# Modulated transformer block with attention, state-space mixing and a squared-ReLU MLP

A Trainium2 kernel in Tile, and a series of changes to it. Each change is traced through the code, then its result is given.

The kernel streams weight tiles of [128, 1024] through the "wraw" slots, splits each into a rounded part on ScalarE and a remainder on VectorE, and multiplies them on TensorE into PSUM banks of tag "mm" (five slots) and "ax" (three slots). The input projection runs in the segments of `SEGS`; partial sums leave a bank through ScalarE copies and return later as seeds. Side work such as the modulation vectors, the state-space tables and the attention sits in named lanes, and `step()` pops lane jobs by a credit after each streamed weight tile. Places of idle SBUF tiles are lent to `raw()` up to a given tile count. Tile inserts the semaphores and slot waits, while `after()` and `hot()` only shape the order of instructions.

## The inputs

The reference program's inputs, by name, type and shape:

~~~text
x: float32 [1, 256, 2048]
c: float32 [1, 2048]
rel_bias: float32 [32, 8]
w_ada: float32 [1, 2048, 12288]
b_ada: float32 [1, 12288]
norm_mix_g: float32 [1, 2048]
w_in: float32 [1, 2048, 8192]
ssm_a_re: float32 [1, 64, 64]
ssm_a_im: float32 [1, 64, 64]
ssm_log_dt: float32 [1, 64]
ssm_b_re: float32 [1, 64, 64, 16]
ssm_b_im: float32 [1, 64, 64, 16]
ssm_c_re: float32 [1, 64, 16, 64]
ssm_c_im: float32 [1, 64, 16, 64]
ssm_d: float32 [1, 1024]
w_glu: float32 [1, 1024, 1024]
b_glu: float32 [1, 1024]
w_proj_ssm: float32 [1, 1024, 2048]
w_proj_attn: float32 [1, 1024, 2048]
w_out: float32 [1, 2048, 2048]
norm_mlp_g: float32 [1, 2048]
w_ff1: float32 [1, 2048, 8192]
w_ff2: float32 [1, 8192, 2048]
norm_final_g: float32 [2048]
~~~

## The kernel

This version passes the check below. Parts that the changes do not touch are left out, as marked.

~~~python
import math
from itertools import chain as chain_
from contextlib import ExitStack, nullcontext
import numpy as np
import concourse.bacc as bacc
import concourse.bass as bass
import concourse.tile as tile
from concourse import mybir
from concourse.bass_utils import run_bass_kernel_spmd as _run
from concourse.masks import make_identity
F32 = mybir.dt.float32
F32R = mybir.dt.float32r
I32 = mybir.dt.int32
AF = mybir.ActivationFunctionType
OP = mybir.AluOpType
AX = mybir.AxisListType
P = 128
S = 256
D = 2048
KT = D // P
DFF = 8192
H = 8
EPS = 1e-6
NEG = -1e30
MAGIC = 12582912.0
# ... lines 26 to 33 left out
GELU_A = math.sqrt(0.044715)
GELU_B = math.sqrt(2.0 / math.pi)
VL = 383
OFF = 300
HOT = 4000
# ... lines 39 to 41 left out
SC = 0.0
NS = 2
SL = 3
# ... lines 45 to 49 left out
RSA = 1.0
RS1 = .12
RS2 = .6
SEGS = ((2, 0, 2), (3, 0, 4), (4, 0, 4), (0, 2, 6), (1, 2, 6), (2, 2, 8), (3, 4, 8), (4, 4, 10), (0, 6, 10),
        (1, 6, 12), (2, 8, 12), (3, 8, 14), (4, 10, 16), (3, 14, 16), (0, 10, 16), (1, 12, 16), (2, 12, 16))
XP = ((0, 4), (4, 8), (8, 12), (12, 14), (14, 16))
RAT = 1.5
RSS = .43
RPA = .55
RWO = .62
RM = .55
NP = 4
NB = 10
VTT = 126
TW = 9
def _bucket_onehot():
    d = np.arange(256)
    nf = np.maximum(d, 1).astype(np.float32)
    large = 16 + (np.log(nf / np.float32(16)) / np.float32(math.log(8.0)) * np.float32(16)).astype(np.int32)
    b = np.where(d < 16, d, np.minimum(large, 31))
    oh = np.zeros((32, VL), np.float32)
    oh[b, 255 - d] = 1.0
    return oh
class Kern:
    def __init__(self, ctx, tc, a, out):
        self.tc, self.nc, self.a, self.out = tc, tc.nc, a, out
        e = ctx.enter_context
        self.cp = e(tc.tile_pool(name="cp", bufs=1))
        self.big = e(tc.tile_pool(name="big", bufs=1))
        self.wp = e(tc.tile_pool(name="wp", bufs=3))
        self.ps = e(tc.tile_pool(name="ps", bufs=1, space=bass.MemoryType.PSUM))
        self.dr = e(tc.tile_pool(name="dr", bufs=1, space=bass.MemoryType.DRAM))
        self.lanes = {}
        self.early = True
        self.sown = self.seed = None
        self.pool8 = None
        self.last = self.gate = self.hgate = self.agate = None
        self.gates = []
        self.done = []
        self.ring = [None] * 7
        self.tiles = 0
    def hot(self):
        return self.tc.high_priority(offset=HOT)
    def bank(self, name):
        return self.ps.tile([P, 512], F32, name=name, tag="mm", bufs=5)
# ... lines 95 to 100 left out
    def aux(self, name):
        return self.ps.tile([P, 512], F32, name=name, tag="ax", bufs=3)
    def tmp(self, name):
        return self.bank(name) if self.early else self.aux(name)
    def slot(self, tag, shape, dt=F32, name=None):
        return self.big.tile(shape, dt, name=name or tag, tag=tag, bufs=1)
    def a2(self, name):
        self.ahl = self.slot("AHL", [P, KT, 2, S], F32R, name=name)
        self.ah, self.al = self.ahl[:, :, 0, :], self.ahl[:, :, 1, :]
    def after(self, ins=None):
        return self.tc.issue_after(ins.ins) if ins else nullcontext()
    def pin(self, ins):
        return self.tc.keep_in_program_order(ins)
    def lane(self, name, jobs, rate, credit=0.0):
        self.lanes[name] = [list(jobs), rate, credit]
    def step(self):
        for ln in list(self.lanes.values()):
            ln[2] = min(ln[2] + ln[1], 3.0)
            while ln[0] and ln[2] >= 1.0:
                ln[2] -= 1.0
                ln[0].pop(0)()
    def flush(self, *names):
        for n in names or list(self.lanes):
            while self.lanes[n][0]:
                self.lanes[n][0].pop(0)()
    def raw(self):
        while True:
            e = self.ring.pop(0)
            if e is None:
                self.ring.append(e)
                return self.wp.tile([P, 1024], F32, name="wraw", tag="wraw", bufs=7)
            if self.tiles < e[1]:
                self.ring.append(e)
                return e[0]
    def lend(self, home, until):
        self.ring.append((home, until))
    def lend_x(self, kt, until):
        self.lend(self.x[:, kt:kt + 4, :].rearrange("p k s -> p (k s)"), until)
    def load(self, src, kt, c0):
        w = self.raw()
# ... lines 141 to 144 left out
    def split(self, hi, lo, src):
        with self.after(self.hgate):
            h = self.nc.scalar.copy(hi, src)
        with self.after(self.gate):
            s = self.nc.vector.tensor_sub(lo, src, hi.bitcast(F32))
        self.done.append((s, h))
        return s
    def stream(self, src, kts, c0, homes=None):
        if kts is None:
            tiles = c0
        else:
            tiles = [(kt, c0) for kt in kts] if isinstance(c0, int) else [(kt, c) for kt in kts for c in c0]
        for n, (kt, c) in enumerate(tiles):
            with self.tc.high_priority(offset=OFF):
                w = self.load(src, kt, c)
                if homes and n in homes:
                    hi, lo = homes[n]()
                else:
                    hi = self.wp.tile([P, 1024], F32R, name="whi", tag="whi", bufs=4)
                    lo = self.wp.tile([P, 1024], F32R, name="wlo", tag="wlo", bufs=4)
                self.gate, self.hgate = self.gates.pop(0) if self.gates else (None, None)
                self.split(hi, lo, w)
                self.gate = self.hgate = None
            yield kt, hi, lo
            self.step()
    def seeded(self, name, seeds):
        if self.sown:
            banks, self.sown = self.sown, None
            return banks
        banks = self.four(name)
        for bank, (old, view) in zip(banks, seeds or ()):
            with self.hot():
                self.seed = self.nc.scalar.copy(view(bank), old)
        return banks
    def tile_t(self, banks, hi, lo, xh, xl, first, last, turn=None, blks=range(8)):
        nc = self.nc
        for blk in blks:
# ... lines 182 to 186 left out
            self.mm = nc.tensor.matmul(o, lo[:, c], xh, start=False, stop=last, skip_group_check=True)
    def gemm_t(self, src, kts, c0, xh, xl, koff=0, mid=None, seeds=None, pre=None, units=None):
        banks = self.seeded("pt", seeds)
        n = len(kts)
# ... lines 191 to 195 left out
        return banks
    def gemm_2(self, src, kts, c0s, xh, xl, pre):
        banks = [[self.bank(f"pt{b}") for b in range(4)], [self.aux(f"pu{b}") for b in range(3)]]
        for i, (kt, hi, lo) in enumerate(self.stream(src, kts, c0s)):
# ... lines 200 to 208 left out
    def stream2(self, src, kts, c0):
        for k0 in kts[::2]:
            with self.tc.high_priority(offset=OFF):
                w = self.wp.tile([P, 1024], F32, name="wraw", tag="wraw", bufs=7)
# ... lines 213 to 215 left out
                hi = self.wp.tile([P, 1024], F32R, name="whi", tag="whi", bufs=4)
                lo = self.wp.tile([P, 1024], F32R, name="wlo", tag="wlo", bufs=4)
# ... lines 218 to 222 left out
    def gemm_w(self, src, kts, c0, x2):
# ... lines 224 to 235 left out
        return banks
    def homes(self, at, tags):
        st, out = {}, {}
        def pair(tag, j, n):
# ... lines 240 to 247 left out
        return out
    def gemm_h(self, src, kts, c0, xh, xl, homes, tail, side=3, turns=((), ())):
        nc = self.nc
        banks = [self.bank(f"pn{b}") for b in range(4)]
# ... lines 252 to 277 left out
        yield banks
    def gemm_e(self, src, kts, c0, xh, xl, homes, koff):
        nc = self.nc
        n = len(kts)
# ... lines 282 to 301 left out
        yield then
    def tile_n(self, banks, hi, lo, kt, first, last, turn=None):
        nc = self.nc
        for t in range(2):
            tk = slice(t * P, (t + 1) * P)
            for s in range(2):
# ... lines 308 to 311 left out
                self.mm = nc.tensor.matmul(o, self.ah[:, kt, tk], lo[:, c], start=False, stop=last,
                                           skip_group_check=True)
    def gemm_n(self, src, kts, c0, xh, xl, koff=0, tail=1, seeds=None, pre=None, mid=None):
        nc = self.nc
        banks = self.seeded("pn", seeds)
        n = len(kts)
        held, prev = [], None
        for i, unit in enumerate(self.stream(src, kts, c0)):
            u = (i,) + unit
            held.append(u)
            turn = pre(unit[0]) if pre else None
            if mid and i == n // 2:
                mid()
            for t in range(2):
                if t and n - tail <= i < n - 1:
                    continue
                tk = slice(t * P, (t + 1) * P)
                for s in range(2):
                    o = banks[t * 2 + s]
                    c = slice(s * 512, (s + 1) * 512)
                    for q, kt, hi, lo in held if t else [u]:
                        kx = kt - koff
                        with self.after(prev if tail > 1 and i == n - 1 and t + s else turn):
                            nc.tensor.matmul(o, xh[:, kx, tk], hi[:, c], start=q == 0 and not seeds, stop=False,
                                             skip_group_check=bool(seeds))
                            nc.tensor.matmul(o, xl[:, kx, tk], hi[:, c], start=False, stop=False,
                                             skip_group_check=bool(seeds))
                            self.mm = last = nc.tensor.matmul(o, xh[:, kx, tk], lo[:, c], start=False, stop=q == n - 1,
                                                              skip_group_check=bool(seeds))
                    prev = last
                if t:
                    held = []
        return banks
    def wide(self, *tags):
        out = []
        for tag in tags:
            n = {"VT": 4, "QT": 4}.get(tag, 2)
            t = self.slot(tag, [P, n, 1024], name="w" + tag)
            out += [t[:, i] for i in range(n)]
        return out
    def ada_one(self, kt, bank, dones, turns, behind=None):
# ... lines 353 to 355 left out
        for j in (1, 0):
            for i in range(2):
                w = own.pop(0) if own else self.wp.tile([P, 1024], F32, name="wraw", tag="wraw", bufs=7)
# ... lines 359 to 377 left out
    def ada_two(self, dones):
        nc = self.nc
        st = {}
        own = self.wide("VT", "QT")
        self.vt = own[:4]
        def load(j, i):
            w = st[j, i] = own.pop(0)
            with self.after(self.last):
                self.last = nc.sync.dma_start(w, self.a["wa1"][j, i])
        def total(j, i):
            w = st.pop((j, i)).rearrange("p (k n) -> p k n", k=4)
            if i == 0 and j == 1:
                st["p"] = self.bank("adap")
            p = st["p"][:, 0:256]
            with self.after(self.mm):
                for k in range(4):
                    q = 32 * k
                    self.adap = nc.tensor.matmul(p[q:q + 32, :], self.cz[:, 4 * i + k, :], w[:, k, :], start=i == 0,
                                                 stop=i == 3, tile_position=(0, q), skip_group_check=True)
            if i == 3:
                acc = self.s4[:, 768 + 256 * j:1024 + 256 * j]
                with self.hot():
                    self.scopy = nc.scalar.copy(acc, p)
            return self.adap
        def finish(j):
            acc = self.s4[:, 768 + 256 * j:1024 + 256 * j]
            pc = st["p"][:, 256 + 2 * j:258 + 2 * j]
            for k in range(2):
                with self.after(self.mm):
                    self.adap = nc.tensor.matmul(pc[:, k:k + 1], acc[:, k * P:(k + 1) * P], self.ones[:, 0:1],
                                                 start=True, stop=True, skip_group_check=True)
            dones[1 - j](pc)
            return self.adap
        return [(j, i) for j in (1, 0) for i in range(4)], load, total, finish
    def ada_job(self, vec, k0, n, done):
        nc, v = self.nc, self.nc.vector
        pc = self.cp.tile([P, 2 * n], F32, name="pc", tag=f"pc{n}", bufs=3)
        st = {}
        def load(i):
            w = st[i] = self.raw()
            r0 = vec * D + (k0 + i // 2) * P
            with self.after(self.last):
                ld = nc.sync.dma_start(w, self.a["wat"][r0:r0 + P, (i % 2) * 1024:(i % 2 + 1) * 1024])
            if self.early:
                self.last = ld
        def total(i):
            w = st.pop(i)
            with self.after(self.agate or self.done[-1][0]):
                v.scalar_tensor_tensor(w, w, 1.0, self.cb[:, (i % 2) * 1024:(i % 2 + 1) * 1024], op0=OP.mult,
                                       op1=OP.mult, accum_out=pc[:, i:i + 1])
            if i == 2 * n - 1:
                s = self.cp.tile([P, n], F32, name="pcs", tag=f"pcs{n}", bufs=2)
                v.tensor_add(s, pc[:, 0::2], pc[:, 1::2])
                done(s)
        return [(lambda i=i: load(i), lambda i=i: total(i)) for i in range(2 * n)]
    def ahead(self, units):
        def job(i):
            if i < len(units):
                units[i][0]()
            if i:
                units[i - 1][1]()
        return [lambda i=i: job(i) for i in range(len(units) + 1)]
    def cb_part(self, i, gate=None):
        p = self.aux("adab")
        for k in range(4):
            self.nc.tensor.transpose(p[:, k * P:(k + 1) * P], self.rc[:, 4 * i + k:4 * i + k + 1].to_broadcast([P, P]),
                                     self.ident)
        with self.after(gate):
            self.nc.scalar.copy(self.cb[:, 512 * i:512 * i + 512], p)
    def ada_bcast(self, cols, dst, gate=None):
        p = self.aux("adab")
        for i in range(4):
            with self.after(gate):
                self.nc.tensor.transpose(p[:, i * P:(i + 1) * P], cols[:, i:i + 1].to_broadcast([P, P]), self.ident)
        self.nc.scalar.copy(dst, p)
    def col(self, name, n):
        return self.cp.tile([P, n], F32, name=name, tag=name)
# ... lines 455 to 482 left out
        def piece(t, c):
            with self.after(None if self.early else self.last):
                self.nc.sync.dma_start(self.x[:, t, c], self.a["x"][0, t * P:(t + 1) * P, c])
        return [lambda t=t, c=c: piece(t, slice(c, c + 1024)) for c in (0, 1024) for t in range(2)]
    def rstd(self, ss, n, name, base=None):
        nc = self.nc
        v = self.cp.tile([P, n], F32, name=name + "v", tag=name + "v")
        s = self.cp.tile([P, n], F32, name=name + "s", tag=name + "s")
        t = self.cp.tile([P, n], F32, name=name + "t", tag=name + "t")
# ... lines 492 to 532 left out
    def scale_x(self, kts):
        x = self.x[:, kts[0]:kts[-1] + 1, :]
        self.nc.vector.tensor_mul(x, x, self.R[:, None, :].to_broadcast([P, len(kts), S]))
    def make_h0(self, kt, A, B):
        nc, v = self.nc, self.nc.vector
        h = self.big.tile([P, 2, S], F32, name="htmp", tag="htmp", bufs=1)
# ... lines 539 to 543 left out
    def make_h1(self, kts, A, B):
        nc, v = self.nc, self.nc.vector
        for ks in self.pairs(kts):
            o = slice(ks[0], ks[-1] + 1)
            h = self.big.tile([P, 2, S], F32, name="htmp", tag="htmp", bufs=1)
# ... lines 549 to 554 left out
    def bias_prep(self):
# ... lines 556 to 558 left out
        rb = self.cp.tile([32, H], F32, name="rb", tag="rb")
# ... lines 560 to 566 left out
        self.scr = self.dr.tile([P, VL], F32, name="scr")
# ... lines 568 to 574 left out
    def tmp32(self, i):
        return self.tz0[:, 1024 + 32 * i:1056 + 32 * i]
# ... lines 577 to 627 left out
    def ssm_sines(self, after):
# ... lines 629 to 637 left out
        AB = self.col("AB", 128)
        A = AB.rearrange("p (c k j) -> p c k j", c=2, k=2)
# ... lines 640 to 683 left out
    def ssm_cc(self):
        self.cc = self.slot("QT", [P, 2, 32, 4, 16], name="cc")
        for i in range(2):
            self.nc.scalar.activation(self.cc[:, i, :, 0, :], self.ct[:, i], AF.Copy, scale=1.0 - 2.0 * i)
    def cmul(self, orr, oi, ar, ai, xr, xi, neg=False):
        v = self.nc.vector
        n = int(np.prod(xr.shape[2:]))
# ... lines 691 to 702 left out
    def parts(self, build, part):
        ops = []
        def job(i):
            if i == 0:
                ops.extend(build(part))
            with self.after(self.done[-1][0]):
                for op in ops[2 * i:2 * i + 2]:
                    op()
# ... lines 711 to 768 left out
    def ssm_diag(self):
        self.RT = self.slot("RT", [P, 32, 64], name="rt")
        self.nc.vector.tensor_mul(self.RT, self.id2[:, None, :].to_broadcast([P, 32, 64]),
                                  self.d2[:, :, None].to_broadcast([P, 32, 64]))
# ... lines 773 to 778 left out
    def pairs(self, kts):
        return [kts[i:i + 2] for i in range(0, len(kts), 2)]
# ... lines 781 to 788 left out
    def put_h(self, x, kts):
        self.xr = self.slot("RT", [P, 8, S], name="xr")
        for ks, p in zip(self.pairs(kts), self.make_h_t(x, kts)):
            self.nc.scalar.copy(self.xr[:, ks[0] - kts[0]:ks[-1] + 1 - kts[0], :], p.rearrange("p (k s) -> p k s", s=S))
    def make_h(self, kts, A, B):
        nc = self.nc
        for ks in self.pairs(kts):
            h = self.big.tile([P, 2, S], F32, name="htmp", tag="htmp", bufs=1)
# ... lines 797 to 801 left out
    def attn1(self, h):
# ... lines 803 to 809 left out
        st = self.cp.tile([P, 6], F32, name="ast", tag="ast", bufs=2)
# ... lines 811 to 834 left out
    def attn_jobs(self):
        def job(*fs):
            def run():
                for f, h in fs:
                    f(h)
            return run
# ... lines 841 to 853 left out
    def hop_in(self):
        self.U2 = self.slot("S4", [P, 4, 512], name="u2")
        self.hop(False, self.nc.gpsimd)
    def hop_out(self):
        self.yT = self.slot("S3", [P, 4, 8, 64], name="yT")
        self.hop(True, self.nc.gpsimd)
# ... lines 860 to 864 left out
    def ssm_table(self, b):
        nc, v = self.nc, self.nc.vector
        if b == 0:
            self.tbl = self.slot("S3", [P, 2, 2, 512], name="tbl")
        cs, sn = self.tbl[:, b % 2, 0], self.tbl[:, b % 2, 1]
        v.tensor_mul(sn.rearrange("p (k c) -> p k c", c=64), self.cvec[:, None, :].to_broadcast([P, 8, 64]),
                     self.g[:, b::4, None].to_broadcast([P, 8, 64]))
        if b < 2:
            v.tensor_scalar(cs, sn, MAGIC, MAGIC, op0=OP.add, op1=OP.subtract)
        else:
            nc.scalar.activation(cs, sn, AF.Identity, bias=self.mpos)
            nc.scalar.activation(cs, cs, AF.Identity, bias=self.mneg)
        v.tensor_sub(cs, sn, cs)
    def ssm_trigs(self, bs):
        nc = self.nc
        with self.hot():
            t = [self.tbl[:, b % 2, i] for b in bs for i in (0, 1)]
            cs, sn = t[0::2], t[1::2]
            for c, s in zip(cs, sn):
                self.pin(nc.scalar.activation(s, c, AF.Sin, scale=SIN2PI))
            for c in cs:
                self.pin(nc.scalar.activation(c, c, AF.Abs))
            for c in cs:
                self.pin(nc.scalar.activation(c, c, AF.Sin, scale=-2.0 * math.pi, bias=self.hpi))
    def ssm_trig(self, b):
        nc = self.nc
        cs, sn = self.tbl[:, b % 2, 0], self.tbl[:, b % 2, 1]
        nc.scalar.activation(sn, cs, AF.Sin, scale=SIN2PI)
        nc.scalar.activation(cs, cs, AF.Abs)
        nc.scalar.activation(cs, cs, AF.Sin, scale=-2.0 * math.pi, bias=self.hpi)
# ... lines 895 to 929 left out
    def ssm_ys(self, b):
        nc = self.nc
        p = self.aux("ys")
        for k in range(8):
            c = slice(k * 64, (k + 1) * 64)
            j = 4 * k + b
            for i in range(3):
                for h in range(2):
                    q = slice(64 * h, 64 * h + 64)
                    if i < 2:
                        nc.tensor.matmul(p[q, c], self.cc[q, i, j].rearrange("p s c -> p (s c)"),
                                         self.sri[q, b % 2, i, c], start=i == 0, stop=False)
                    else:
                        nc.tensor.matmul(p[q, c], self.RT[q, j, :], self.U2[q, b, c], start=False, stop=True)
        nc.scalar.copy(self.U2[:, b, :], p)
    def ssm_gelu(self):
        nc, v = self.nc, self.nc.vector
        for h in range(4):
            y = self.U2[:, h, :]
            t = self.big.tile([P, 512], F32, name="gt", tag="htmp", bufs=1)
            with self.after(self.done[-1][1]):
                nc.scalar.activation(t, y, AF.Square, scale=GELU_A)
            v.scalar_tensor_tensor(t, t, 1.0, y, op0=OP.add, op1=OP.mult)
            nc.scalar.activation(t, t, AF.Tanh, scale=GELU_B)
            nc.scalar.activation(t, t, AF.Identity, scale=0.5, bias=self.half)
            v.tensor_mul(y, t, y)
    def body(self):
        nc, a, v = self.nc, self.a, self.nc.vector
        with self.hot():
            self.s4 = self.slot("S4", [P, 2048], name="s4")
            self.tz0 = self.slot("T", [P, 2048], name="tz0")
            rc = self.tz0[:, 1408:1424]
            nc.sync.dma_start(rc, a["ccol"])
            self.ones = self.s4[:, 128:256]
            v.memset(self.ones, 1.0)
            self.eps = self.col("epsc", 1)
            v.memset(self.eps, EPS)
            nc.scalar.activation(self.col("dum0", 1), self.eps, AF.Silu)
            x = self.x = self.slot("X16", [P, KT, S], name="xt")
            for k0, k1 in XP:
# ... lines 970 to 981 left out
        def fin_scale(vec, A, g, k0, n):
            s = slice(k0, k0 + n)
            def f(acc):
                v.tensor_add(A[:, s], acc, self.bada[vec][:, s])
                v.scalar_tensor_tensor(A[:, s], A[:, s], 1.0, g()[:, s], op0=OP.add, op1=OP.mult)
            return f
        def fin_shift(vec, B, k0, n):
            s = slice(k0, k0 + n)
            return lambda acc: v.tensor_add(B[:, s], acc, self.bada[vec][:, s])
        def mod1(k0, n):
            return (self.ada_job(1, k0, n, fin_scale(1, A1, lambda: self.gmix, k0, n))
                    + self.ada_job(0, k0, n, fin_shift(0, B1, k0, n)))
        def mod2(ch):
            return (self.ada_job(4, 4 * ch, 4, fin_scale(4, A2, lambda: self.gmlp, 4 * ch, 4))
                    + self.ada_job(3, 4 * ch, 4, lambda acc: (fin_shift(3, B2, 4 * ch, 4)(acc), mods.add(ch))))
# ... lines 997 to 1021 left out
        def par(f):
            with self.after(self.done[-1][0]):
                f()
# ... lines 1025 to 1048 left out
        def qk_home(i):
            return [(self.qk[:, i, 2 * b:2 * b + 2, :], pair) for b in range(4)]
        def v_home():
            return [(self.v[:, b // 2, (b % 2) * 512:(b % 2 + 1) * 512], lambda p: p) for b in range(4)]
# ... lines 1053 to 1057 left out
        def g_home(part):
            if part and "p" not in gpart:
                gpart["p"] = self.slot("S4", [P, 2, 1024], name="gp")
            if not part:
                self.ga = self.slot("X16", [P, 2, 2, 1024], name="ga")
            t = gpart["p"] if part else self.ga[:, 0]
            return [(t[:, b // 2, (b % 2) * 512:(b % 2 + 1) * 512], lambda p: p) for b in range(4)]
        gpart = {}
        def evac(homes, banks, after=None):
            for (d, view), bank in zip(homes, banks):
                with self.hot(), self.after(after):
                    after = nc.scalar.copy(d, view(bank))
            return after
        held = []
        def late_evac(after):
            if held:
                return evac(*held.pop(), after=after)
        g1t = {}
        def gcol(vec, ch, acc):
            s = self.cp.tile([P, 4], F32, name="gc", tag=f"gc{ch}", bufs=1)
            v.tensor_add(s, acc, self.bada[vec][:, 4 * ch:4 * ch + 4])
            return s
        def fin_g1(ch):
            def f(acc):
                g1t[ch] = gcol(2, ch, acc)
            return f
        def g1_row(ch):
            while ch not in g1t:
                self.lanes["ada"][0].pop(0)()
            if ch == 0:
                g1t["t"] = self.slot("S4", [P, D], name="g1b")
            self.ada_bcast(g1t[ch], g1t["t"][:, ch * 512:(ch + 1) * 512])
        late = self.ahead(sum([self.ada_job(2, 4 * ch, 4, fin_g1(ch)) for ch in range(4)], [])
                          + mod2(0) + mod2(1) + mod2(2) + mod2(3))
        ready = {0, 1}
        def need(kt):
            while kt not in ready:
                self.lanes["ada"][0].pop(0)()
        cols = (1024, 2048, 3072, 0, 4096)
        begun = set()
        homes = (lambda: qk_home(0), lambda: qk_home(1), v_home, u_home, lambda: g_home(True))
        def sow(which):
            self.sown = self.seeded("pn" if which in (2, 4) else "pt", homes[which]())
            return self.seed
        def qkvu(which, k0, k1, pre=None, after=None, hold=True):
            old = homes[which]() if which in begun else None
            gemm = self.gemm_n if which in (2, 4) else self.gemm_t
            pre = pre or need
            def hook(kt):
                turn = pre(kt)
                if kt == k0 + 2:
                    c = late_evac(self.hcast if k0 == 2 and which == 0 else self.done[-1][1])
                    if after in begun and self.pool8 is not None:
                        with self.after(c):
                            self.gates = [(None, c), (None, sow(after))]
                    elif c:
                        self.gates = [(None, c)]
                return turn
            banks = gemm(win, range(k0, k1), cols[which], self.ah, self.al, seeds=old, pre=hook)
            begun.add(which)
            out = (g_home(False) if which == 4 and k1 == KT else homes[which](), banks)
            if hold:
                held.append(out)
            elif which == 4:
                swap(out, homes[3]())
            else:
                evac(*out)
        def swap(out, seeds):
            self.sown, c = [], None
            for (d, view), bank, (old, sv) in zip(*out, seeds):
                with self.hot():
                    n = self.bank("pt")
                    self.sown.append(n)
                    with self.after(c):
                        c = nc.scalar.copy(sv(n), old)
                    with self.after(c):
                        c = nc.scalar.copy(d, view(bank))
        def units_ug(pre):
            order = [(3, 0), (3, 1), (4, 0), (4, 1), (3, 2), (3, 3), (4, 2), (4, 3)]
            banks = {}
            for i, (kt, hi, lo) in enumerate(self.stream(win, None, [(kt, cols[w]) for w, kt in order])):
                w = order[i][0]
                turn = pre(kt)
                if i == 0:
                    self.gates = [(None, late_evac(turns["a"]))]
                if w not in banks:
                    banks[w] = self.four("pn" if w == 4 else "pt")
                if w == 4:
                    self.tile_n(banks[w], hi, lo, kt, kt == 0, kt == 3, turn)
                else:
                    self.tile_t(banks[w], hi, lo, self.ah[:, kt, :], self.al[:, kt, :], kt == 0, kt == 3, turn)
                if i == 7:
                    with self.after(evac(u_home(), banks[3], self.done[-1][1])):
                        self.gates = [(None, sow(0)), (None, None), (self.hsplit, None)]
            held.append((g_home(True), banks[4]))
            begun.update((3, 4))
        def fin_h(k0):
            fin = fin_shift(0, B1, k0, 2)
            def f(acc):
                fin(acc)
                with self.hot():
                    self.make_h1(range(k0, k0 + 2), A1, B1)
                self.hsplit, self.hcast = self.done[-1]
                ready.update((k0, k0 + 1))
                if k0 == 6:
                    self.lend_x(4, 52)
                if k0 == 4:
                    self.lanes["ada"][1] = R1
                if k0 == KT - 2:
                    self.lanes["ada"][1] = R3
                    self.lanes["ssm"][1] = SR2
# ... lines 1169 to 1189 left out
        def cc():
            with self.after(self.done[-1][1]):
                self.ssm_cc()
        self.lane("par", [lambda: par(self.ssm_angles), lambda: par(self.ssm_exps), lambda: None, lambda: par(self.ssm_ratio)],
# ... lines 1194 to 1196 left out
        for n, u in enumerate(SEGS):
            if n == 0:
                qkvu(*u, pre=early)
                units_ug(early)
            if n < 3:
                continue
            qkvu(*u, after=SEGS[n + 1][0] if n < NB else None, hold=n < NB)
            if n == 13:
                self.hop_in()
                self.lane("tab", [lambda: None] * 4 + [lambda: self.ssm_table(0), lambda: self.ssm_table(1),
                                                       lambda: self.ssm_trigs((0, 1))], 0.7)
            if n == NB:
                self.pool8 = None
            if n == 14:
                self.lanes["ada"][1] = R4
        self.flush("ssm", "tab")
        ga = self.ga
        self.asc = ga[:, 1, :, 0:768]
        self.yatt = self.slot("T", [P, 8, S], name="yatt")
        gb = self.slot("S1", [P, 2, 2, 1024], name="gb")
        def scan(b):
            self.ssm_scan(b)
        def table(b):
            self.ssm_table(b)
            self.ssm_trig(b)
        def lend_vt():
            for w in self.wide("VT"):
                self.lend(w, VTT)
        bgl = []
        for b in range(4):
            bgl += [lambda b=b: self.ssm_in(b), lambda b=b: scan(b)]
            if b == 3:
                bgl.insert(-1, lend_vt)
            if b:
                bgl.append(lambda b=b: self.ssm_ys(b - 1))
            if b < 2:
                bgl.append(lambda b=b: table(b + 2))
        bgl.append(lambda: self.ssm_ys(3))
        bgl.append(self.ssm_gelu)
        bgl.append(self.hop_out)
        self.lane("m", self.attn_jobs() + [self.ssm_start], RAT, -2.0)
        self.lanes["ada"][1] = RS0
        def to_ssm():
            self.flush("m")
# ... lines 1241 to 1260 left out
        def proj_attn(cg):
            return cg, self.gemm_n(a["w_proj_attn"][0], range(8), cg * 1024, yh, yl)
# ... lines 1263 to 1282 left out
        for b in range(4):
            t = sg[:, b]
            for k in range(2):
                nc.scalar.activation(t[:, k], banks[b][:, k * S:(k + 1) * S], AF.Sigmoid,
                                     bias=self.bglu[:, 2 * b + k:2 * b + k + 1])
            s = slice(2 * b, 2 * b + 2)
# ... lines 1289 to 1292 left out
        self.a2("mh")
        mh, ml = self.ah, self.al
        def merged(cg, t, c):
            p = self.aux("trm")
            for k in range(4):
                nc.tensor.transpose(p[:, k * P:(k + 1) * P], ga[:, cg, t, c * 512 + k * P:c * 512 + (k + 1) * P],
                                    self.ident)
            ks, tk = slice(cg * 8 + 4 * c, cg * 8 + 4 * c + 4), slice(t * P, (t + 1) * P)
            self.split(mh[:, ks, tk], ml[:, ks, tk], p.rearrange("p (k s) -> p k s", s=P))
        for cg in range(2):
            banks = self.gemm_n(a["w_proj_ssm"][0], range(8), cg * 1024, gg[:, 0], gg[:, 1])
            for b in range(4):
                c = slice((b % 2) * 512, (b % 2 + 1) * 512)
                d = ga[:, cg, b // 2, c]
                v.tensor_mul(d, d, banks[b])
                v.tensor_add(d, d, gb[:, cg, b // 2, c])
# ... lines 1309 to 1311 left out
        self.lane("x", self.load_x(), .25, -.5)
        self.lane("g1", [lambda ch=ch: g1_row(ch) for ch in range(4)], .25)
        self.lanes["ada"][1] = RWO
        x1 = self.x
        xs = self.slot("S1", [P, 2, D], name="xs")
        sq = self.col("sq", 8)
        for cg in range(2):
            if cg:
# ... lines 1320 to 1343 left out
            def root():
                with self.after(self.done[-1][1]):
                    nc.scalar.activation(self.col("dum1", 1), self.eps, AF.Sqrt)
# ... lines 1347 to 1352 left out
        def scale2(c, t):
            o, i_ = xs[:, t, c * 512:(c + 1) * 512], x1[:, t, c * 512:(c + 1) * 512]
            return v.tensor_scalar(o, i_, rs2[t], None, op0=OP.mult)
        scaled, roots = {}, {}
        def norm2(t, turn):
            add1(t)
            turn()
            with self.hot():
                ss = self.col(f"ss2{t}", 1)
                self.pin(v.reduce_sum(ss, sq[:, 4 * t:4 * t + 4], axis=AX.X))
                rs2[t] = self.rstd(ss, 1, f"r2{t}")
                roots[t] = self.sq_last
                scaled[t] = [scale2(c, t) for c in range(2)][0]
                trh = []
                for c in range(2):
                    trh.append(self.tmp("trh"))
                    for k in range(4):
                        kt = 4 * c + k
                        self.turned[2 * t + c] = nc.tensor.transpose(
                            trh[c][:, k * P:(k + 1) * P], xs[:, t, kt * P:(kt + 1) * P], self.ident)
            def piece(c):
                tk = slice(t * P, (t + 1) * P)
                with self.hot():
                    h = self.big.tile([P, 4, P], F32, name="htmp", tag="htmp", bufs=1)
                    for k in range(4):
                        kt = 4 * c + k
                        nc.scalar.activation(h[:, k], trh[c][:, k * P:(k + 1) * P], AF.Identity,
                                             scale=A2[:, kt:kt + 1], bias=B2[:, kt:kt + 1])
                    self.split(mh[:, 4 * c:4 * c + 4, tk], ml[:, 4 * c:4 * c + 4, tk], h)
                return self.done[-1]
            return piece
        while not mods >= {0, 1}:
            self.lanes["ada"][0].pop(0)()
        piece0 = norm2(0, lambda: None)
        h00 = piece0(0)
        next(parts)
        h01 = []
        piece1 = norm2(1, lambda: h01.append(piece0(1)))
        h01 = h01[0]
        piece1(0)
        h1 = piece1(1)[0]
        self.gates = [(None, None)] + [(scaled[0], None)] * 2 + [(scaled[0], roots[0])] * 2 + [(h01[0], h00[1])]
        self.gates += [(scaled[1], self.square), (scaled[1], roots[1])]
        g2b = self.slot("S3", [P, D], name="g2b")
        def fin_g2(ch):
            return lambda acc: self.ada_bcast(gcol(5, ch, acc), g2b[:, ch * 512:(ch + 1) * 512])
        late2 = self.ahead(sum([self.ada_job(5, 4 * ch, 4, fin_g2(ch)) for ch in range(4)], []))
        w1, w2 = a["w_ff1"][0], a["w_ff2"][0]
        ffs = {}
        def ff0(part):
            f = ffs[0] = self.slot("QT", [P, 2, 8, S], F32R, name="ff")
            self.pool8 = False
            banks = self.gemm_n(w1, range(8, KT), 0, self.ah, self.al)
            for b in range(4):
                t, s = b // 2, b % 2
                y = part[:, 2 * b:2 * b + 2].rearrange("p k s -> p (k s)")
                v.tensor_add(y, y, banks[b])
                nc.scalar.activation(y, y, AF.Relu)
                p = self.aux("trf")
                for k in range(4):
                    nc.tensor.transpose(p[:, k * P:(k + 1) * P], y[:, k * P:(k + 1) * P], self.ident)
                nc.scalar.activation(y, p, AF.Square)
                o = f[:, :, 4 * s:4 * s + 4, t * P:(t + 1) * P]
                self.split(o[:, 0], o[:, 1], y.rearrange("p (k s) -> p k s", s=P))
# ... lines 1417 to 1447 left out
        bases = {}
        def last2(t, o, c, q, keep=None, hot=True, first=None):
            keep = keep or (lambda ins: ins)
            d = acc[:, t, c]
# ... lines 1452 to 1487 left out
        for g in range(NP):
# ... lines 1489 to 1491 left out
            if g == 0:
                halves = self.gemm_h(w1, range(0, 8), 0, mh, ml, self.homes(4, ("VT", "QT")), 8,
                                     turns=(((5, 3),), ()))
                for t in range(2):
                    banks = next(halves)
                    for b in (2 * t, 2 * t + 1):
                        nc.scalar.copy(part[:, 2 * b:2 * b + 2, :].rearrange("p k s -> p (k s)"), banks[b])
            for i in range(2 if g else 0):
                banks = self.gemm_w(w1, range(0, 8), g * 1024 + i * 512, self.ahl)
                for b in range(4):
                    with self.hot():
                        nc.scalar.copy(part[:, 4 * i + b], banks[b][:, S:2 * S])
                        v.tensor_add(part[:, 4 * i + b], part[:, 4 * i + b], banks[b][:, 0:S])
            parts.append(part)
            if g == 0:
                self.gates = []
                self.agate = h1
                for job in range(4):
                    if self.lanes["ada"][0]:
                        self.lanes["ada"][0].pop(0)()
                self.agate = None
                self.lanes["ada"][1] = max(RM, len(self.lanes["ada"][0]) / (8 * NP - 8))
                with self.after(h1):
                    for c in (2, 3):
                        for t in range(2):
                            scale2(c, t)
                self.put_h(xs, range(8, KT))
        self.flush()
        self.make_h(range(8, KT), A2, B2)
        self.lane("ada", late2, 0.3)
        acc = None
        for i, g in enumerate((1, 0, 2, 3, 4, 5, 6, 7)):
            if g:
# ... lines 1525 to 1537 left out
            ff2((1, 0, 2, 3, 4, 5, 6)[i - 1])
        with self.after(self.done[-1][1]):
            nc.scalar.activation(self.col("dum2", 1), self.eps, AF.Sqrt)
        ff2(7)
_INS = ["x", "rel_bias", "w_in", "w_glu", "w_proj_ssm", "w_proj_attn", "w_out", "w_ff1", "w_ff2", "norm_final_g"]
def _layouts(i):
    f = lambda n: np.asarray(i[n])[0]
    cols = [f("norm_mix_g").reshape(16, P), f("norm_mlp_g").reshape(16, P), f("b_glu").reshape(8, P),
            f("b_ada").reshape(96, P)]
    rep2 = lambda z: np.repeat(z.reshape(32, 2), 64, axis=1)
    d = np.broadcast_to(f("ssm_d").reshape(32, 2, 1, 16), (32, 2, 4, 16)).reshape(32, P)
    spar = [f("ssm_a_re").reshape(32, P), f("ssm_a_im").reshape(32, P), rep2(f("ssm_log_dt")), d]
    b = [f("ssm_b_" + s).reshape(32, 2, 64, 16).transpose(1, 2, 0, 3).reshape(P, 32, 16) for s in ("re", "im")]
    c = [f("ssm_c_" + s).reshape(32, 2, 16, 64).transpose(1, 3, 0, 2).reshape(P, 32, 16) for s in ("re", "im")]
    return {"xt": f("x").T.reshape(KT, P, S).transpose(1, 0, 2), "wat": f("w_ada").T,
            "cols": np.concatenate(cols).T, "spar": np.concatenate(spar).T,
            "ccol": f("c").reshape(KT, P).T,
            "wa0": np.stack([np.stack([f("w_ada")[:, j * D + k * P:j * D + k * P + P].reshape(2, 8, P, P)
                                       .transpose(0, 2, 1, 3).reshape(2, P, 1024) for j in (0, 1)])
                             for k in (0, 1)]),
            "wa1": np.stack([f("w_ada")[:, j * D + 256:j * D + 512].reshape(4, 4, P, 256).transpose(0, 2, 1, 3)
                             .reshape(4, P, 1024) for j in (0, 1)]),
            "bt": np.stack(b, 1), "ct": np.stack(c, 1)}
def kernel(**inputs):
    nc = bacc.Bacc("TRN2", target_bir_lowering=False, num_devices=1, dynamic_dma_scratch_size=4096)
    arrays, aps = {}, {}
    host = {n: np.ascontiguousarray(inputs[n]) for n in _INS}
    host.update({n: np.ascontiguousarray(z) for n, z in _layouts(inputs).items()})
    host["onehot"] = _bucket_onehot()
    for name, arr in host.items():
        arrays[f"in_{name}_dram"] = arr
        aps[name] = nc.dram_tensor(f"in_{name}_dram", arr.shape, mybir.dt.from_np(arr.dtype),
                                   kind="ExternalInput").ap()
    out = nc.dram_tensor("out_0_dram", (1, S, D), F32, kind="ExternalOutput").ap()
# ... lines 1572 to 1576 left out
~~~

## The check

Each version is built for the chip and then run in the instruction-level simulator with its race detector on. The run must end, and the outputs must be finite and agree with the reference within bounds. A version can fail by a data race (a PSUM bank conflict among them), a semaphore race, a deadlock, NaN or inf, wrong values, a read of memory that it has not written, or a refusal by the build. The simulator fills memory that was never written with NaN and refuses most reads of bytes that still belong to an earlier tile. Tile gives a tile its slot at its first write; tiles of one tag take their slots in the order in which the code first writes them, while other ready work may be reordered; a deadlock over slots is found when the kernel is built.

## Change 1, to the kernel above

~~~diff
--- before.py
+++ after.py
@@ -80,6 +80,7 @@
         self.ps = e(tc.tile_pool(name="ps", bufs=1, space=bass.MemoryType.PSUM))
         self.dr = e(tc.tile_pool(name="dr", bufs=1, space=bass.MemoryType.DRAM))
         self.lanes = {}
+        self.due = []
         self.early = True
         self.sown = self.seed = None
         self.pool8 = None
@@ -114,15 +115,18 @@
     def lane(self, name, jobs, rate, credit=0.0):
         self.lanes[name] = [list(jobs), rate, credit]
     def step(self):
+        self.settle()
         for ln in list(self.lanes.values()):
             ln[2] = min(ln[2] + ln[1], 3.0)
             while ln[0] and ln[2] >= 1.0:
                 ln[2] -= 1.0
                 ln[0].pop(0)()
     def flush(self, *names):
+        self.settle()
         for n in names or list(self.lanes):
             while self.lanes[n][0]:
                 self.lanes[n][0].pop(0)()
+                self.settle()
     def raw(self):
         while True:
             e = self.ring.pop(0)
@@ -437,6 +441,18 @@
             if i:
                 units[i - 1][1]()
         return [lambda i=i: job(i) for i in range(len(units) + 1)]
+    def soon(self, units):
+        def job(u):
+            u[0]()
+            self.due.append(u[1])
+        return [lambda u=u: job(u) for u in units]
+    def settle(self):
+        due, self.due = self.due, []
+        for f in due:
+            f()
+    def pull(self):
+        self.lanes["ada"][0].pop(0)()
+        self.settle()
     def cb_part(self, i, gate=None):
         p = self.aux("adab")
         for k in range(4):
@@ -1083,23 +1099,23 @@
             return f
         def g1_row(ch):
             while ch not in g1t:
-                self.lanes["ada"][0].pop(0)()
+                self.pull()
             if ch == 0:
                 g1t["t"] = self.slot("S4", [P, D], name="g1b")
             self.ada_bcast(g1t[ch], g1t["t"][:, ch * 512:(ch + 1) * 512])
-        late = self.ahead(sum([self.ada_job(2, 4 * ch, 4, fin_g1(ch)) for ch in range(4)], [])
+        late = self.soon(sum([self.ada_job(2, 4 * ch, 4, fin_g1(ch)) for ch in range(4)], [])
                           + mod2(0) + mod2(1) + mod2(2) + mod2(3))
         ready = {0, 1}
         def need(kt):
             while kt not in ready:
-                self.lanes["ada"][0].pop(0)()
+                self.pull()
         cols = (1024, 2048, 3072, 0, 4096)
         begun = set()
         homes = (lambda: qk_home(0), lambda: qk_home(1), v_home, u_home, lambda: g_home(True))
         def sow(which):
             self.sown = self.seeded("pn" if which in (2, 4) else "pt", homes[which]())
             return self.seed
-        def qkvu(which, k0, k1, pre=None, after=None, hold=True):
+        def qkvu(which, k0, k1, pre=None, after=None, hold=True, nxt=None):
             old = homes[which]() if which in begun else None
             gemm = self.gemm_n if which in (2, 4) else self.gemm_t
             pre = pre or need
@@ -1118,7 +1134,7 @@
             out = (g_home(False) if which == 4 and k1 == KT else homes[which](), banks)
             if hold:
                 held.append(out)
-            elif which == 4:
+            elif nxt == 3:
                 swap(out, homes[3]())
             else:
                 evac(*out)
@@ -1200,7 +1216,7 @@
                 units_ug(early)
             if n < 3:
                 continue
-            qkvu(*u, after=SEGS[n + 1][0] if n < NB else None, hold=n < NB)
+            qkvu(*u, after=SEGS[n + 1][0] if n < NB else None, hold=n < NB, nxt=SEGS[n + 1][0] if n + 1 < len(SEGS) else None)
             if n == 13:
                 self.hop_in()
                 self.lane("tab", [lambda: None] * 4 + [lambda: self.ssm_table(0), lambda: self.ssm_table(1),
@@ -1382,7 +1398,7 @@
                 return self.done[-1]
             return piece
         while not mods >= {0, 1}:
-            self.lanes["ada"][0].pop(0)()
+            self.pull()
         piece0 = norm2(0, lambda: None)
         h00 = piece0(0)
         next(parts)
@@ -1396,7 +1412,7 @@
         g2b = self.slot("S3", [P, D], name="g2b")
         def fin_g2(ch):
             return lambda acc: self.ada_bcast(gcol(5, ch, acc), g2b[:, ch * 512:(ch + 1) * 512])
-        late2 = self.ahead(sum([self.ada_job(5, 4 * ch, 4, fin_g2(ch)) for ch in range(4)], []))
+        late2 = self.soon(sum([self.ada_job(5, 4 * ch, 4, fin_g2(ch)) for ch in range(4)], []))
         w1, w2 = a["w_ff1"][0], a["w_ff2"][0]
         ffs = {}
         def ff0(part):
@@ -1508,7 +1524,7 @@
                 self.agate = h1
                 for job in range(4):
                     if self.lanes["ada"][0]:
-                        self.lanes["ada"][0].pop(0)()
+                        self.pull()
                 self.agate = None
                 self.lanes["ada"][1] = max(RM, len(self.lanes["ada"][0]) / (8 * NP - 8))
                 with self.after(h1):
~~~

The change replaces ahead() by soon() for late and late2, with totals queued in self.due until settle() runs them, and makes swap() depend on the next segment being 3. Two things are to be checked: whether every queued total runs before g1t, mods, A2, B2 or g2b is needed, and whether swap() after segment (2, 8, 12) finds "mm" slots that free in write order.

A job of `soon()` loads a unit and appends its total to `self.due`. `step()` settles first, `pull()` settles after its pop, and `flush()` settles before its loop and after each pop. `g1_row` and the `mods` loop repeat `pull()` until their value exists, and the 32 units of `mod2(2)` and `mod2(3)` stand behind the last one they need. A total pending at the full `self.flush()` runs before `make_h` reads A2 and B2. `late2` has 32 jobs at 0.3: the last load falls in step 107 and its total in step 108, while the 33rd job of `ahead()` needed step 110 or later, so g2b is complete sooner.

Segment n = 10 is (2, 8, 12), not held, with `nxt` 3. Its hook at kt 10 evacuates the group held from n = 9, so its own four banks occupy at most four of five "mm" slots. The first seed copy in `swap()` takes a free slot. Then `nc.scalar.copy(d, view(bank))` empties an old bank, and `after(c)` places the next seed copy behind it. Each new bank thus follows a release already issued.

Verdict: it passes the check.

Result: the version passed the check.

## Change 2, on top of change 1

This one passes the check and is taken as given; a later change starts from it.

~~~diff
--- before.py
+++ after.py
@@ -1115,7 +1115,7 @@
         def sow(which):
             self.sown = self.seeded("pn" if which in (2, 4) else "pt", homes[which]())
             return self.seed
-        def qkvu(which, k0, k1, pre=None, after=None, hold=True, nxt=None):
+        def qkvu(which, k0, k1, pre=None, after=None, hold=True):
             old = homes[which]() if which in begun else None
             gemm = self.gemm_n if which in (2, 4) else self.gemm_t
             pre = pre or need
@@ -1134,7 +1134,7 @@
             out = (g_home(False) if which == 4 and k1 == KT else homes[which](), banks)
             if hold:
                 held.append(out)
-            elif nxt == 3:
+            elif which in (2, 4):
                 swap(out, homes[3]())
             else:
                 evac(*out)
@@ -1216,7 +1216,7 @@
                 units_ug(early)
             if n < 3:
                 continue
-            qkvu(*u, after=SEGS[n + 1][0] if n < NB else None, hold=n < NB, nxt=SEGS[n + 1][0] if n + 1 < len(SEGS) else None)
+            qkvu(*u, after=SEGS[n + 1][0] if n < NB else None, hold=n < NB)
             if n == 13:
                 self.hop_in()
                 self.lane("tab", [lambda: None] * 4 + [lambda: self.ssm_table(0), lambda: self.ssm_table(1),
~~~

## Change 3, on top of change 1

~~~diff
--- before.py
+++ after.py
@@ -56,11 +56,12 @@
 RAT = 1.5
 RSS = .43
 RPA = .55
-RWO = .62
+RWO = .72
 RM = .55
 NP = 4
 NB = 10
 VTT = 126
+VT2 = 182
 TW = 9
 def _bucket_onehot():
     d = np.arange(256)
@@ -82,7 +83,7 @@
         self.lanes = {}
         self.due = []
         self.early = True
-        self.sown = self.seed = None
+        self.sown = self.seed = self.units = None
         self.pool8 = None
         self.last = self.gate = self.hgate = self.agate = None
         self.gates = []
@@ -398,11 +399,13 @@
                     q = 32 * k
                     self.adap = nc.tensor.matmul(p[q:q + 32, :], self.cz[:, 4 * i + k, :], w[:, k, :], start=i == 0,
                                                  stop=i == 3, tile_position=(0, q), skip_group_check=True)
-            if i == 3:
-                acc = self.s4[:, 768 + 256 * j:1024 + 256 * j]
-                with self.hot():
-                    self.scopy = nc.scalar.copy(acc, p)
+            if i == 3 and j:
+                drain(j)
             return self.adap
+        def drain(j):
+            acc = self.s4[:, 768 + 256 * j:1024 + 256 * j]
+            with self.hot():
+                self.scopy = nc.scalar.copy(acc, st["p"][:, 0:256])
         def finish(j):
             acc = self.s4[:, 768 + 256 * j:1024 + 256 * j]
             pc = st["p"][:, 256 + 2 * j:258 + 2 * j]
@@ -410,6 +413,8 @@
                 with self.after(self.mm):
                     self.adap = nc.tensor.matmul(pc[:, k:k + 1], acc[:, k * P:(k + 1) * P], self.ones[:, 0:1],
                                                  start=True, stop=True, skip_group_check=True)
+            if j:
+                drain(0)
             dones[1 - j](pc)
             return self.adap
         return [(j, i) for j in (1, 0) for i in range(4)], load, total, finish
@@ -962,9 +967,12 @@
         nc, v = self.nc, self.nc.vector
         for h in range(4):
             y = self.U2[:, h, :]
-            t = self.big.tile([P, 512], F32, name="gt", tag="htmp", bufs=1)
+            t = self.gts[h % 2]
             with self.after(self.done[-1][1]):
-                nc.scalar.activation(t, y, AF.Square, scale=GELU_A)
+                sq = nc.scalar.activation(t, y, AF.Square, scale=GELU_A)
+            if h == 0:
+                with self.after(sq):
+                    nc.scalar.activation(self.col("dum3", 1), self.eps, AF.Sigmoid)
             v.scalar_tensor_tensor(t, t, 1.0, y, op0=OP.add, op1=OP.mult)
             nc.scalar.activation(t, t, AF.Tanh, scale=GELU_B)
             nc.scalar.activation(t, t, AF.Identity, scale=0.5, bias=self.half)
@@ -1129,25 +1137,32 @@
                     elif c:
                         self.gates = [(None, c)]
                 return turn
-            banks = gemm(win, range(k0, k1), cols[which], self.ah, self.al, seeds=old, pre=hook)
+            more = {}
+            if self.units:
+                more["units"], self.units = self.units, None
+            banks = gemm(win, range(k0, k1), cols[which], self.ah, self.al, seeds=old, pre=hook, **more)
             begun.add(which)
             out = (g_home(False) if which == 4 and k1 == KT else homes[which](), banks)
             if hold:
                 held.append(out)
-            elif nxt == 3:
-                swap(out, homes[3]())
+            elif nxt and nxt[0] == 3:
+                units = self.stream(win, range(*nxt[1:]), cols[3])
+                begin = [next(units), next(units)]
+                self.units = chain_(begin, units)
+                swap(out, homes[3](), self.done[-1][1])
             else:
                 evac(*out)
-        def swap(out, seeds):
-            self.sown, c = [], None
+        def swap(out, seeds, c):
+            self.sown, first = [], True
             for (d, view), bank, (old, sv) in zip(*out, seeds):
                 with self.hot():
                     n = self.bank("pt")
                     self.sown.append(n)
-                    with self.after(c):
-                        c = nc.scalar.copy(sv(n), old)
-                    with self.after(c):
+                    with self.after(None if first else c):
+                        s = nc.scalar.copy(sv(n), old)
+                    with self.after(c if first else s):
                         c = nc.scalar.copy(d, view(bank))
+                    first = False
         def units_ug(pre):
             order = [(3, 0), (3, 1), (4, 0), (4, 1), (3, 2), (3, 3), (4, 2), (4, 3)]
             banks = {}
@@ -1216,14 +1231,14 @@
                 units_ug(early)
             if n < 3:
                 continue
-            qkvu(*u, after=SEGS[n + 1][0] if n < NB else None, hold=n < NB, nxt=SEGS[n + 1][0] if n + 1 < len(SEGS) else None)
+            qkvu(*u, after=SEGS[n + 1][0] if n < NB else None, hold=n < NB, nxt=SEGS[n + 1] if n + 1 < len(SEGS) else None)
             if n == 13:
                 self.hop_in()
                 self.lane("tab", [lambda: None] * 4 + [lambda: self.ssm_table(0), lambda: self.ssm_table(1),
                                                        lambda: self.ssm_trigs((0, 1))], 0.7)
             if n == NB:
                 self.pool8 = None
-            if n == 14:
+            if n == 15:
                 self.lanes["ada"][1] = R4
         self.flush("ssm", "tab")
         ga = self.ga
@@ -1236,7 +1251,9 @@
             self.ssm_table(b)
             self.ssm_trig(b)
         def lend_vt():
-            for w in self.wide("VT"):
+            places = self.wide("VT")
+            self.gts = [places[3][:, i * 512:(i + 1) * 512] for i in range(2)]
+            for w in places[:3]:
                 self.lend(w, VTT)
         bgl = []
         for b in range(4):
@@ -1315,6 +1332,8 @@
                                     self.ident)
             ks, tk = slice(cg * 8 + 4 * c, cg * 8 + 4 * c + 4), slice(t * P, (t + 1) * P)
             self.split(mh[:, ks, tk], ml[:, ks, tk], p.rearrange("p (k s) -> p k s", s=P))
+        for w in self.wide("VT"):
+            self.lend(w, VT2)
         for cg in range(2):
             banks = self.gemm_n(a["w_proj_ssm"][0], range(8), cg * 1024, gg[:, 0], gg[:, 1])
             for b in range(4):
@@ -1561,7 +1580,8 @@
     cols = [f("norm_mix_g").reshape(16, P), f("norm_mlp_g").reshape(16, P), f("b_glu").reshape(8, P),
             f("b_ada").reshape(96, P)]
     rep2 = lambda z: np.repeat(z.reshape(32, 2), 64, axis=1)
-    d = np.broadcast_to(f("ssm_d").reshape(32, 2, 1, 16), (32, 2, 4, 16)).reshape(32, P)
+    d = f("ssm_d").reshape(16, 2, 2, 16).transpose(0, 2, 1, 3).reshape(32, 2, 1, 16)
+    d = np.broadcast_to(d, (32, 2, 4, 16)).reshape(32, P)
     spar = [f("ssm_a_re").reshape(32, P), f("ssm_a_im").reshape(32, P), rep2(f("ssm_log_dt")), d]
     b = [f("ssm_b_" + s).reshape(32, 2, 64, 16).transpose(1, 2, 0, 3).reshape(P, 32, 16) for s in ("re", "im")]
     c = [f("ssm_c_" + s).reshape(32, 2, 16, 64).transpose(1, 3, 0, 2).reshape(P, 32, 16) for s in ("re", "im")]
~~~

The change prefetches two units before swap(), delays one ada_two drain, moves the gelu scratch to VT, lends VT again until VT2, retunes lane rates, and reorders ssm_d on the host. Two things are to be checked: whether the order of d matches the head order of spar, b and c, and whether the VT places in gts and the ring are out of use when VT is next written.

In `_layouts`, `spar` keeps `reshape(32, P)` for its state blocks, and `b` and `c` keep their leading (32, 2), so head 2j + h sits at row j, half h. The new `d` reads head 4a + 2i + h at index (a, i, h), and `transpose(0, 2, 1, 3)` stores it at row 2a + h, half i. Row 2a, half 1 receives head 4a + 2 where 4a + 1 belongs, and row 2a + 1, half 0 receives 4a + 1 where 4a + 2 belongs: 32 of 64 heads carry another head's values. `ssm_diag` scales `self.id2` by `self.d2` into `RT`. `ssm_ys` adds `self.RT[q, j, :]` times `U2` to the same `p[q, c]` as `self.cc[q, i, j]`, whose order did not move. Those heads get a wrong skip term, which `ssm_gelu` passes on.

`gts` holds the two halves of `places[3]`, and only `places[:3]` enter the ring there, so no place lent by `lend_vt` shares bytes with `gts`; the later `self.wide("VT")` makes a new tile of the tag, whose first write waits for the old tile's release. `raw()` drops an entry once `self.tiles` reaches its limit. These places hold scratch and weights; the output is wrong through `d`.

Verdict: it gives wrong values.

Result: the version gave wrong values.

~~~text
output 0 (1, 256, 2048): relative error 4.572e-01 (under 2e-2 is asked for); farthest at (0, 165, 1552): -10.707685470581055 for 37.77043151855469
~~~

## Change 4, on top of change 2

~~~diff
--- before.py
+++ after.py
@@ -122,7 +122,6 @@
                 ln[2] -= 1.0
                 ln[0].pop(0)()
     def flush(self, *names):
-        self.settle()
         for n in names or list(self.lanes):
             while self.lanes[n][0]:
                 self.lanes[n][0].pop(0)()
@@ -1115,7 +1114,7 @@
         def sow(which):
             self.sown = self.seeded("pn" if which in (2, 4) else "pt", homes[which]())
             return self.seed
-        def qkvu(which, k0, k1, pre=None, after=None, hold=True):
+        def qkvu(which, k0, k1, pre=None, after=None, hold=True, nxt=None):
             old = homes[which]() if which in begun else None
             gemm = self.gemm_n if which in (2, 4) else self.gemm_t
             pre = pre or need
~~~

The change removes the settle() call at the start of flush(), leaving the one after each popped job, and gives qkvu a nxt parameter that no line uses. Two things are to be checked: whether any total still in self.due runs before make_h reads A2 and B2 after the full flush(), and whether wraw tiles awaiting totals keep valid slots while flush("ssm", "tab") and flush("m") run.

A job of `soon()` only loads; its total waits in `self.due` for `settle()`. The remaining calls stand at the top of `step()`, in `pull()`, and in `flush()` behind a pop, so a `flush()` that finds its lists empty settles nothing. The "ada" rate becomes `max(RM, len(self.lanes["ada"][0]) / (8 * NP - 8))`, which, with 14 or more units left, spreads them over 24 steps, so the list can run out on the last step of passes 1 to 3. That step settles first and pops afterwards. The unit it pops is the last of `mod2(3)`, i = 7 of `ada_job(3, 12, 4, ...)`, whose total calls `fin_shift(3, B2, 12, 4)`. `self.flush()` then pops nothing, and `make_h(range(8, KT), A2, B2)` reads B2[:, 12:16] before that write.

During `flush("ssm", "tab")` and `flush("m")` a waiting wraw tile keeps its slot. The credit cap of 3.0 allows three such loads per step, and one stream tile precedes the next `settle()`: four of seven slots. The fault is the missing B2 write.

Verdict: it reads memory that it has not written, or goes out of bounds.

Result: the version read memory that it had not written, or went out of bounds.

~~~text
RuntimeError: Attempt to read data for sbuf tensor B2_113 (id: 24) accessed memory that's uninitialized
~~~
